# A change to a kernel

A Trainium2 kernel in raw Bass. Each change is traced through the code before it is run; then its result is given, and at the end why.

## The inputs

From the reference program:

~~~python
D_MODEL = 1024
BATCH = 1
SEQ = 256
DEPTH = 1
DEC_BATCH = 1
DEC_SEQ = 1024
PAST_LEN = 128
D_MIX = D_MODEL
POOL_WIDTH = D_MIX // 2
POOL_WINDOWS = (2, 4, 8, 16)
POOL_GROUP = POOL_WIDTH // len(POOL_WINDOWS)
MLSTM_WIDTH = D_MIX - POOL_WIDTH
MLSTM_HEADS = 4
MLSTM_HEAD_DIM = MLSTM_WIDTH // MLSTM_HEADS
CHUNK = 128
N_GATE_COLS = 4 * MLSTM_HEADS
OFF_POOL = 0
OFF_Q = OFF_POOL + POOL_WIDTH
OFF_K = OFF_Q + MLSTM_WIDTH
OFF_V = OFF_K + MLSTM_WIDTH
OFF_O = OFF_V + MLSTM_WIDTH
OFF_G = OFF_O + MLSTM_WIDTH
P_IN = OFF_G + N_GATE_COLS
N_GROUPS = 4
EXPERTS_PER_GROUP = 8
N_EXPERTS = N_GROUPS * EXPERTS_PER_GROUP
TOP_K_INNER = 2
D_EXPERT = D_MODEL // 2
MOE_BLOCK = 128
EPS = 1e-6
kernel_name = "hymba_pool_mlstm_hmoe_encoder"
_drawn_inputs = setup_inputs
def setup_inputs(seed: int = 0) -> dict:
    key = jax.random.key(seed)
    ks = jax.random.split(key, 20)
    f32 = jnp.float32
    nrm = lambda k, shape, s: jax.random.normal(k, shape, f32) * s
    H = MLSTM_HEADS
    i_bias = nrm(ks[6], (DEPTH, 2 * H), 0.1)
    f_bias = jnp.tile(jnp.linspace(3.0, 6.0, H, dtype=f32), 2)[None, :] + nrm(ks[7], (DEPTH, 2 * H), 0.1)
    return {
        "x_prompt": nrm(ks[0], (BATCH, SEQ, D_MODEL), 1.0),
        "x_sample": nrm(ks[1], (DEC_BATCH, DEC_SEQ, D_MODEL), 1.0),
        "norm1_g": 1.0 + nrm(ks[2], (DEPTH, D_MODEL), 0.05),
        "w_in": nrm(ks[3], (DEPTH, D_MODEL, P_IN), D_MODEL ** -0.5),
        "pool_w": nrm(ks[4], (DEPTH, len(POOL_WINDOWS), POOL_GROUP, POOL_GROUP), POOL_GROUP ** -0.5),
        "pool_scale": 1.0 + nrm(ks[5], (DEPTH, POOL_WIDTH), 0.1),
        "gate_b": jnp.concatenate([i_bias, f_bias], axis=-1),
        "head_norm_g": 1.0 + nrm(ks[8], (DEPTH, MLSTM_WIDTH), 0.05),
        "w_out": nrm(ks[9], (DEPTH, D_MIX, D_MODEL), D_MIX ** -0.5),
        "norm2_g": 1.0 + nrm(ks[10], (DEPTH, D_MODEL), 0.05),
        "router_group_w": nrm(ks[11], (DEPTH, D_MODEL, N_GROUPS), D_MODEL ** -0.5),
        "router_group_b": nrm(ks[12], (DEPTH, N_GROUPS), 0.01),
        "router_expert_w": nrm(ks[13], (DEPTH, D_MODEL, N_GROUPS, EXPERTS_PER_GROUP), D_MODEL ** -0.5),
        "router_expert_b": nrm(ks[14], (DEPTH, N_GROUPS, EXPERTS_PER_GROUP), 0.01),
        "expert_w_gate": nrm(ks[15], (DEPTH, N_EXPERTS, D_MODEL, D_EXPERT), D_MODEL ** -0.5),
        "expert_w_up": nrm(ks[16], (DEPTH, N_EXPERTS, D_MODEL, D_EXPERT), D_MODEL ** -0.5),
        "expert_w_down": nrm(ks[17], (DEPTH, N_EXPERTS, D_EXPERT, D_MODEL), D_EXPERT ** -0.5),
        "final_norm_g": 1.0 + nrm(ks[18], (D_MODEL,), 0.05),
    }
def setup_inputs(seed=0):
    import zlib
    import numpy as np
    out = dict(_drawn_inputs(seed))
    spreads = {}
    factors = {'router_group_b': 3.399, 'router_expert_b': 3.554}
    for name, (base, spread) in spreads.items():
        noise = np.random.default_rng([zlib.crc32(name.encode()), seed]).standard_normal(out[name].shape)
        drawn = base * np.exp(spread * noise) if base else spread * noise
        out[name] = __import__('jax').numpy.asarray(drawn.astype(out[name].dtype))
    for name, factor in factors.items():
        out[name] = (out[name] * factor).astype(out[name].dtype)
    return out
~~~

## The kernel

This version passes the check below. Parts that the changes do not touch are left out, as marked.

~~~python
from contextlib import ExitStack
import numpy as np
import concourse.bass as bass
from concourse import mybir
F32 = mybir.dt.float32
F32R = mybir.dt.float32r
BF16 = mybir.dt.bfloat16
I32 = mybir.dt.int32
ALU = mybir.AluOpType
ACT = mybir.ActivationFunctionType
AX = mybir.AxisListType
P = 128
KB = 1024
EPS = 1e-6
MASKED = -1e30
def build(nc, x_prompt, x_sample, norm1_g, w_in, pool_w, pool_scale, gate_b, head_norm_g, w_out,
          norm2_g, router_group_w, router_group_b, router_expert_w, router_expert_b,
          expert_w_gate, expert_w_up, expert_w_down, final_norm_g, y_prompt, y_sample):
    S0, D = x_prompt.shape[1:]
    S1 = x_sample.shape[1]
    T = S0 + S1
    NT = T // P
    C0 = S0 // P
    KD = D // P
    NG = pool_w.shape[1]
    WINDOWS = (2, 4, 8, 16)
    H = head_norm_g.shape[1] // P
    PW, MW = NG * P, H * P
    GR = router_group_w.shape[2]
    EPG = router_expert_w.shape[3]
    E = GR * EPG
    F = expert_w_gate.shape[3]
    KF = F // P
    NL = GR + E
    CAP = T
# ... lines 36 to 41 stand in the diff
    ogate_dram = nc.dram_tensor("ogateT", (MW, T), F32).ap()
    rows_dram = nc.dram_tensor("gate_rows", (NT, H // 2, 4, 2, P), F32).ap()
    units_dram = nc.dram_tensor("mlstm_units", (NT, H // 2, P, 5, 2, P), F32).ap()
# ... lines 45 to 48 left out
    def at(name, off, shape, dt):
        return nc.alloc_sbuf_tensor_at(name, shape, dt, offset=off)
    def const(name, shape, dt=F32):
        size = int(np.prod(shape[1:])) * (2 if dt == BF16 else 4)
        off = top[0]
        top[0] += (size + 31) // 32 * 32
        return at(name, off, shape, dt)
    ident = const("ident", [P, P])
# ... lines 57 to 70 left out
    rowval = const("rowval", [P, 2, NT], I32)
# ... lines 72 to 77 left out
    slot_i = const("slot_i", [P, NT, 2], I32)
    ROWS = top[0]
    inter_rows = const("inter_rows", [P, T])
    negm_rows = const("negm_rows", [P, T])
    mixf = at("mixf", ROWS, [P, 2, KD, P], F32)
    rt = at("rt", ROWS + 8 * KB, [P, 512], F32)
    sentinel = at("sentinel", ROWS, [80, E * CAP // 80], I32)
    mprev = const("mprev", [64, NT])
    mlast = const("mlast", [64, NT])
    rgs = const("rgs", [P, NT, GR])
# ... lines 88 to 94 stand in the diff
    xT_lo = at("xT_lo", X0 + 40 * KB, [P, KD, T], F32R)
    W0 = X0 + 80 * KB
    w_hi = at("w_hi", W0, [P, 4, KD, P], F32R)
    w_lo = at("w_lo", W0 + 16 * KB, [P, 4, KD, P], F32R)
    w_st = at("w_st", W0 + 32 * KB, [P, 2, KD, P], F32)
    Q0 = W0 + 40 * KB
# ... lines 101 to 111 left out
    g1_b = at("g1_b", A0 + 20 * KB, [P, D], F32)
# ... lines 113 to 117 left out
    END = V0 + 8 * KB
# ... lines 119 to 133 left out
    N_FAR = 4
# ... lines 135 to 143 left out
    def cbuf(name, shape, dt=F32):
# ... lines 145 to 151 left out
    x1 = at("x1", END - 4 * NT * D, [P, NT, D], F32)
    g2_b = at("g2_b", X0 + 72 * KB, [P, D], F32)
# ... lines 154 to 157 left out
    def mbuf(name, shape, dt=F32):
# ... lines 159 to 161 left out
    NST, NRG = 12, 6
    gx = mbuf("gx", [P, 2, D])
    yo = mbuf("yo", [P, 2, D])
    sg = mbuf("sg", [P, F])
    hh = mbuf("hh", [P, F])
    e_st = mbuf("e_st", [P, NST, 2, 512])
# ... lines 168 to 172 left out
    ht_lo = mbuf("ht_lo", [P, 2, KF, P], F32R)
    rows_to = mbuf("rows_to", [P, NT * E + 1], I32)
# ... lines 175 to 183 stand in the diff
    ctx = ExitStack()
    with ctx:
# ... lines 186 to 192 stand in the diff
        small_done, first_load = sem("small_done"), sem("first_load")
        pool_step, consts_done, bias_zero, edges_done, gate_slot_zero = (
            sem(n) for n in ("pool_step", "consts_done", "bias_zero", "edges_done", "gate_slot_zero"))
        sq_done, root_done, xn_done, xt_ready, xhi_done, xlo_done = (
            sem(n) for n in ("sq_done", "root_done", "xn_done", "xt_ready", "xhi_done", "xlo_done"))
        pads_zero, whi_done, wlo_done, proj_ready, act_took, gates_took, v_took = (
            sem(n) for n in ("pads_zero", "whi_done", "wlo_done", "proj_ready", "act_took", "gates_took", "v_took"))
        pooled, mixer_ready, ev_full = sem("pooled"), sem("mixer_ready"), sem("ev_full")
        g_abs, g_exp, g_ln, rows_ready, turned, dec_ready, cols_done, v_ones, inter_done, rows_out = (
            sem(n) for n in ("g_abs", "g_exp", "g_ln", "rows_ready", "turned", "dec_ready", "cols_done", "v_ones",
                             "inter_done", "rows_out"))
        blk_in = [sem(f"blk_in{i}") for i in range(5)]
        blk_out = [sem(f"blk_out{i}") for i in range(5)]
        masked, kq_ready, wgt_done, s_done = (sem(n) for n in ("masked", "kq_ready", "wgt_done", "s_done"))
        tile_in = [sem(f"tile_in{i}") for i in range(NT)]
        num_ready, kv_ready, rdn_done, state_done, h_done = (
            sem(n) for n in ("num_ready", "kv_ready", "rdn_done", "state_done", "h_done"))
# ... lines 210 to 216 stand in the diff
                             "mixhi_done", "mixlo_done"))
        out_ready, x1_done, x1root_done, xn2_done, x1T_ready, x1T_done, logits_ready, logits_taken = (
            sem(n) for n in ("out_ready", "x1_done", "x1root_done", "xn2_done", "x1T_ready", "x1T_done", "logits_ready",
                             "logits_taken"))
        xn2_out = [sem(f"xn2_out{i}") for i in range(2)]
        list_out = [sem(f"list_out{i}") for i in range(2)]
        chosen_done, rank_ready, slots_done, count_ready, rounds_done, wexp_done = (
            sem(n) for n in ("chosen_done", "rank_ready", "slots_done", "count_ready", "rounds_done", "wexp_done"))
        e_load = [sem(f"e_load{i}") for i in range(NST)]
        first_rows, later_rows = sem("first_rows"), sem("later_rows")
        gx_load = [sem(f"gx_load{i}") for i in range(2)]
        ehi_done, elo_done, piece_used, no_row, gx_zero, ext_ready, exhi_done, exlo_done = (
            sem(n) for n in ("ehi_done", "elo_done", "piece_used", "no_row", "gx_zero",
                             "ext_ready", "exhi_done", "exlo_done"))
        sg_done, h_ready, ht_ready, hthi_done, htlo_done, y_left, y_right, row_picked, row_placed = (
# ... lines 232 to 238 stand in the diff
        U, G, U_LAST, O, K, Q, VV = 0, NG - 1, NG, NG + 1, NG + 1 + H, NG + 1 + 2 * H, NG + 1 + 3 * H
# ... lines 240 to 291 left out
            return step not in (C0 - 1, NT - 1)
        def states_kept(n):
            return sum(carries(m // 2) for m in range(n))
        def unit_sem(n):
            return n if n < N_FAR else N_FAR + (n - N_FAR) % 4
        def unit_signals(n):
            return 32 if n < N_FAR else 16
        def units_signalled(i, upto=NU):
            return sum(unit_signals(n) for n in range(upto) if unit_sem(n) == i)
        def complete_after(t):
            return 2 * (C0 if t < C0 else max(t, NT - 1 + C0 - t) + 1)
        order = sorted(range(NT), key=complete_after)
# ... lines 304 to 325 left out
        def slot_loads(i, b):
            return 8 * i + 16 - 8 * b
# ... lines 328 to 332 left out
        def gu_piece(i, c):
            if isinstance(i, int) and i == 0:
                return c, c, c % NRG, 1
            return 12 * i - 4 + c, (8 + c) % NST, (2 + c) % NRG, i + c // 4
# ... lines 337 to 341 left out
        def _(sp):
            def slice_in(m):
# ... lines 344 to 353 left out
                c = COL[first] + (m - first) * P
# ... lines 355 to 361 stand in the diff
                (wpool[:, :, :], pool_w[0].rearrange("g c e -> c g e")),
# ... lines 363 to 366 left out
                (g2_cols[:, :], norm2_g[0].rearrange("(p k) -> p k", k=KD)),
                (rbias[:, 0:GR], router_group_b[0:1, :].broadcast_to([P, GR])),
                (rbias[:, GR:NL], router_expert_b[0:1].rearrange("a g e -> a (g e)").broadcast_to([P, E])),
            ):
                sp.dma_start(dst, src).then_inc(consts_in, 16)
# ... lines 372 to 387 left out
            def block_in(i):
# ... lines 389 to 399 left out
                rows = rows_dram[ck, pair, :, :, :]
                for tile, first, stop in stages[st]:
                    n = min(stop, 4) - first
                    sp.dma_start(tile[:, 0:n, :, :].rearrange("p j h n -> p (j h n)"),
                                 rows[first:first + n, :, :].rearrange("j h n -> (j h n)").unsqueeze(0)
                                 .broadcast_to([P, n * 2 * P])).then_inc(blk_in[st], 16)
# ... lines 406 to 412 left out
            def unit_load(n):
                step, d, ck = unit(n)
                if n >= N_FAR + 4:
                    sp.wait_ge(num_ready, n - 3)
                    wait(sp, kv_ready, states_kept(n - 3))
                arrived = tile_in[unit_sem(n)]
                first, stop = (WGT_B, KEY_B + 1) if d else (WGT_F, QI_F + 1)
                parts = 2 * (stop - first)
                src = units_dram[ck, :, :, first:stop, :, :].rearrange("b p j h n -> p b (j h) n")
                if n < N_FAR:
                    for pair in range(H // 2):
                        t = 2 * n + pair
                        sp.dma_start(first_units[:, 0:parts, t * P:(t + 1) * P], src[:, pair, :, :]).then_inc(arrived, 16)
                    return
                sp.dma_start(units[(n - N_FAR) % 4][:, :, 0:parts, :], src).then_inc(arrived, 16)
# ... lines 428 to 480 left out
                        mixer_in(i)
# ... lines 482 to 488 stand in the diff
                x_again(i)
            def piece_in(piece, src, d2):
                number, slot, _, _ = piece
                wait(sp, elo_done, number - NST + 1)
                dst = e_st[:, slot, :, :]
# ... lines 494 to 524 left out
            n_half = load_half_steps(sp)
            with sp.Fori(2, n_half) as j:
                step(2 * j)
                step(2 * j + 1)
# ... lines 529 to 542 stand in the diff
        def _(pool):
            def x_in_tile(t):
# ... lines 545 to 550 left out
            pool.memset(ident[:, :], 0.0).then_inc(pool_step, 1)
# ... lines 552 to 571 left out
            pool.iota(rowval[:, :, :], pattern=[[T, 2], [P, NT]], base=0, channel_multiplier=1).then_inc(consts_done, 1)
            pool.iota(sentinel[:, :], pattern=[[0, E * CAP // 80 // P], [1, P]], base=2 * T,
                      channel_multiplier=0).then_inc(pool_step, 1)
            pool.iota(ramp_i[:, 0:EPG], pattern=[[-1, EPG]], base=EPG, channel_multiplier=0).then_inc(pool_step, 1)
            pool.iota(ramp_i[:, EPG:EPG + E], pattern=[[1, E]], base=0, channel_multiplier=0).then_inc(pool_step, 1)
# ... lines 577 to 589 stand in the diff
                    logw = stage_part(stage_of(i), WGT_B if d else WGT_F)
                    ins = pool.affine_select(out=logw, in_=logw, compare_op=ALU.is_ge, fill=MASKED, base=0,
                                             pattern=[[0, 2], [sign, P]], channel_multiplier=-sign)
                ins.then_inc(masked, 1)
            def entries_out(i):
                pool.wait_ge(slots_done, i + 1)
                for k in range(2):
                    pool.indirect_dma_start(
                        out=list_dram, out_offset=bass.IndirectOffsetOnAxis(ap=slot_i[:, i, k:k + 1], axis=0),
                        in_=rowval[:, k, order[i]:order[i] + 1], in_offset=None).then_inc(list_out[i % 2], 16)
# ... lines 600 to 611 left out
            def rows_in(i, b):
                wait(pool, ext_ready, i - 1)
                if isinstance(i, int):
                    rows = rows_to[:, i:i + 1]
                else:
                    pool.tensor_copy(row_of[:, b:b + 1], rows_to[:, bass.ds(i, 1)]).then_inc(row_picked, 1)
                    pool.wait_ge(row_picked, i - 4)
                    pool.sem_inc(pool_past, 1)
                    rows = row_of[:, b:b + 1]
                pool.indirect_dma_start(
                    out=gx[:, b, :], out_offset=None, in_=xn2_dram,
                    in_offset=bass.IndirectOffsetOnAxis(ap=rows, axis=0),
                    bounds_check=2 * T - 1, oob_is_err=False).then_inc(gx_load[b], 16)
            def rows_out(i, b):
                pool.wait_ge(y_left, i + 1)
                pool.wait_ge(y_right, i + 1)
                pool.tensor_copy(row_to[:, b:b + 1], rows_to[:, bass.ds(i, 1)]).then_inc(row_placed, 1)
                pool.wait_ge(row_placed, i + 1)
                pool.sem_inc(pool_past, 1)
# ... lines 631 to 655 stand in the diff
                (a_hi, a_lo), (b_hi, b_lo) = a, b
                pe.matmul(out, a_hi, b_hi, start=start, stop=False)
# ... lines 658 to 661 left out
            def x_transposes(t):
# ... lines 663 to 665 left out
                for k in range(KD):
                    last = pe.transpose(psum[:, 4 + 2 * (t % 2) + k // 4, (k % 4) * P:(k % 4 + 1) * P],
# ... lines 668 to 673 left out
            def mix_pooled(g):
# ... lines 675 to 677 left out
                for s in range(len(SEGS)):
# ... lines 679 to 684 left out
                    for col, seq, m in parts:
                        first = pos[seq] + a + col - (S0 if seq else 0)
                        last = pe.matmul(out[:, col:col + m], wpool[:, g, :], u_ext[:, g, first:first + m],
# ... lines 688 to 706 left out
            for n, (kind, m, s) in enumerate(proj):
# ... lines 708 to 711 left out
                for k in range(KD):
                    last = product3(psum[:, n % 4, 0:length], (w_hi[:, m % 4, k, :], w_lo[:, m % 4, k, :]),
# ... lines 714 to 721 left out
                if kind == "o" and n + 1 < NPROJ and proj[n + 1][0] == "k":
                    pe.wait_ge(ev_full, place["a", NG - 1, 2] + 1)
                    pe.wait_ge(rows_ready, 1)
                    for c in range(NT):
                        for kind, row in enumerate((g_m, g_i, g_b)):
                            o = (c % 3) * 108 + kind * 36
                            last = pe.transpose(psum[:, 4 + c // 3, o:o + 36], row[0:36, c * P:(c + 1) * P],
                                                ident[0:36, 0:36])
                    last.then_inc(turned, 1)
                    for r in range(2 * H):
                        last = pe.matmul(psum[:, 7, 256 + r * NT:256 + (r + 1) * NT], one_row(32 * (r // H) + r % H), mlast[:, :],
                                         start=True, stop=True)
                    last.then_inc(dec_ready, 1)
            for t in range(NT):
# ... lines 736 to 741 left out
                for k in range(KD):
                    tok = slice(t * P, (t + 1) * P)
                    last = product3(psum[:, n % 4, :], (xT_hi[:, k, tok], xT_lo[:, k, tok]),
                                    (w_hi[:, :, k, :], w_lo[:, :, k, :]), k == 0, k == KD - 1)
                last.then_inc(proj_ready, 1)
            def unit_rows(n):
                step, d, ck = unit(n)
                pe.wait_ge(tile_in[unit_sem(n)], units_signalled(unit_sem(n), n + 1))
                if n >= 2:
                    pe.wait_ge(h_done, n - 1)
                    wait(pe, state_done, states_kept(n - 1))
                for h in range(H):
# ... lines 754 to 756 left out
                    last = pe.matmul(out, unit_part(n, h), v[:, ck, h, :], start=from_zero(step), stop=True)
                last.then_inc(num_ready, 1)
                for h in range(H):
                    keys = unit_part(n, 2 * H + h) if d else kT[:, h, ck * P:(ck + 1) * P]
                    if carries(step):
                        last = pe.matmul(psum[:, 4 * (n % 2) + 2 + h // 2, (h % 2) * (P + 1):(h % 2 + 1) * (P + 1)],
# ... lines 763 to 765 left out
            def h_transposes(i):
# ... lines 767 to 769 left out
                for k in range(H):
                    last = pe.transpose(psum[:, 4 if i else 2, k * P:(k + 1) * P],
# ... lines 772 to 850 left out
            def gate_up(i, b):
                pe.wait_ge(exlo_done, i + 1)
                wait(pe, h_ready, i)
                for c in range(8):
                    number, _, r, _ = gu_piece(i, c)
                    pe.wait_ge(elo_done, number + 1)
                    for kk in range(2):
                        k = 2 * (c // 2) + kk
                        last = product3(psum[:, c % 2, :], (ex_hi[:, b, k, :], ex_lo[:, b, k, :]),
                                        (e_hi[:, r, kk, :], e_lo[:, r, kk, :]), k == 0, k == KD - 1)
                    last.then_inc(piece_used, 1)
            def down(piece, i, b, turned=None):
# ... lines 863 to 865 left out
                for c in range(4):
                    number, _, r, _ = piece(c)
                    pe.wait_ge(elo_done, number + 1)
                    for half in range(2):
                        last = product3(psum[:, 4 + half, :], (ht_hi[:, b, c, :], ht_lo[:, b, c, :]),
                                        (e_hi[:, r, half, :], e_lo[:, r, half, :]), c == 0, c == 3)
                    last.then_inc(piece_used, 1)
                    if turned is not None and c == 1:
                        h_turn(turned)
            def h_turn(i):
                pe.wait_ge(h_ready, i + 1)
                for k in range(KF):
                    last = pe.transpose(psum[:, 6, k * P:(k + 1) * P], hh[:, k:F:KF], ident[:, :])
                last.then_inc(ht_ready, 1)
            def step(i, b):
                gate_up(i, b)
# ... lines 882 to 887 stand in the diff
            step(1, 1)
            step(2, 0)
            step(3, 1)
            n_half = load_half_steps(pe)
            with pe.Fori(2, n_half) as j:
# ... lines 893 to 897 left out
        def _(act):
            steps = [0]
            def link(ins):
                steps[0] += 1
                ins.then_inc(act_step, 1)
                act.wait_ge(act_step, steps[0])
# ... lines 904 to 1146 left out
            n_half = load_half_steps(act)
# ... lines 1148 to 1150 left out
            last_i = 2 * n_half - 1
            for c in range(4):
                hi_part(last_piece(last_i, c))
                if c == 0:
# ... lines 1155 to 1164 stand in the diff
        def _(dve):
            steps = [0]
            def link(ins):
                steps[0] += 1
                ins.then_inc(dve_step, 1)
                dve.wait_ge(dve_step, steps[0])
            def w_part(m):
                dve.wait_ge(whi_done, m + 1)
                dve.tensor_tensor(w_lo[:, m % 4, :, :], w_st[:, m % 2, :, :], w_hi[:, m % 4, :, :].bitcast(F32),
                                  ALU.subtract).then_inc(wlo_done, 1)
            def x_part(t):
                dve.wait_ge(xhi_done, t + 1)
                b = 4 + 2 * (t % 2)
                for half in range(2):
                    k = slice(4 * half, 4 * half + 4)
                    ins = dve.tensor_tensor(xT_lo[:, k, t * P:(t + 1) * P],
                                            psum[:, b + half, :].rearrange("p (k n) -> p k n", k=4),
                                            xT_hi[:, k, t * P:(t + 1) * P].bitcast(F32), ALU.subtract)
                ins.then_inc(xlo_done, 1)
            dve.memset(epsc[:, :], EPS)
            dve.memset(onec[:, :], 1.0).then_inc(small_done, 1)
# ... lines 1186 to 1192 stand in the diff
                if t >= 2:
                    dve.wait_ge(xt_ready, t - 1)
                dve.scalar_tensor_tensor(out=xn[:, t % 2, :], in0=x_in[:, t % 3, :], scalar=stat[:, 1, t:t + 1],
                                         in1=g1_b[:, :], op0=ALU.mult, op1=ALU.mult).then_inc(xn_done, 1)
# ... lines 1197 to 1260 left out
            def gate_rows_stabilised():
# ... lines 1262 to 1267 left out
                for a, b in ((0, S0), (S0, T)):
                    ins = dve.tensor_tensor_scan(g_m[:, a:b], g_b[:, a:b], g_e[:, a:b], 0.0, ALU.add, ALU.max)
                link(ins)
                m_end = ends(g_m)
# ... lines 1272 to 1278 stand in the diff
                                              op0=ALU.mult, op1=ALU.subtract))
                link(dve.tensor_tensor(chunked(g_f), chunked(g_e), per_chunk(mlast), ALU.subtract))
# ... lines 1281 to 1284 left out
                dve.tensor_tensor(mlast[:, :], mprev[:, :], mlast[:, :], ALU.subtract).then_inc(rows_ready, 1)
# ... lines 1286 to 1396 left out
            def residual(i):
# ... lines 1398 to 1400 left out
                x1_t = x1[:, t, :].rearrange("p (a n) -> p a n", a=2)
                dve.tensor_tensor(x1_t, x1_t, two(2 * b), ALU.add).then_inc(x1_done, 1)
            def second_norm(i):
                b, t = i % 2, order[i]
                dve.wait_ge(x1root_done, i + 1)
                link(dve.reciprocal(stat[:, 3, i:i + 1], stat[:, 3, i:i + 1]))
# ... lines 1407 to 1413 stand in the diff
            gtop, gr, etop, er, etop2 = (rt[:, 52 + i:53 + i] for i in range(5))
            eq, oh_g, oh_e = rt[:, 60:68], rt[:, 68:72], rt[:, 72:88]
            esel, esel2 = rt[:, 88:96], rt[:, 96:104]
            emask, both, prod, rank = rt[:, 128:160], rt[:, 160:224], rt[:, 224:288], rt[:, 288:320]
            slot_f = rt[:, 320:322]
# ... lines 1419 to 1465 left out
            for t in range(NT + 1):
# ... lines 1467 to 1478 left out
                if t + 4 < NT:
# ... lines 1480 to 1496 stand in the diff
                    k = slice(4 * half, 4 * half + 4)
                    ins = dve.tensor_tensor(ex_lo[:, b, k, :], psum[:, 2 + half, :].rearrange("p (k n) -> p k n", k=4),
                                            ex_hi[:, b, k, :].bitcast(F32), ALU.subtract)
                ins.then_inc(exlo_done, 1)
            def ht_lo_part(i, b):
                dve.wait_ge(hthi_done, i + 1)
                dve.tensor_tensor(ht_lo[:, b, :, :], psum[:, 6, :].rearrange("p (k n) -> p k n", k=KF),
                                  ht_hi[:, b, :, :].bitcast(F32), ALU.subtract).then_inc(htlo_done, 1)
            def y_half(i, b, whole):
# ... lines 1506 to 1515 stand in the diff
                if not split:
                    lo_part(gu_piece(i, 2))
                if not isinstance(i, int) or i >= 2:
                    y_half(i - 2, b, down_piece(i - 1, 3)[0] + 1)
                for c in range(max(split, 3), 8):
# ... lines 1521 to 1527 stand in the diff
                lo_part(gu_piece(0, c))
            dve.memset(rows_to[:, NT * E:NT * E + 1], 2 * T).then_inc(no_row, 1)
            for c in range(2, 6):
                if c == 5:
# ... lines 1532 to 1545 stand in the diff
            with dve.Fori(2, n_half) as j:
                step(2 * j, 0)
                step(2 * j + 1, 1)
            last_i = 2 * n_half - 1
            for c in range(4):
                lo_part(last_piece(last_i, c))
# ... lines 1552 to 1575 stand in the diff
def kernel(**inputs):
    import numpy as _np
# ... lines 1578 to 1591 left out
~~~

## The check

Each version is built for the chip and then run in the instruction-level simulator with its race detector on. The run must end, and the outputs must be finite and agree with the reference within bounds. A version can fail by a data race, a semaphore race, a deadlock, NaN or inf, wrong values, a read of memory that it has not written, or a refusal by the build. The simulator fills memory that was never written with NaN and refuses most reads of bytes that still belong to an earlier tile.

## Change 1, to the kernel above

~~~diff
--- before.py
+++ after.py
@@ -36,6 +36,7 @@
     SEGS = [(0, 512), (512, 512), (1024, 256)]
     assert (NT, KD, NG, H, KF, E) == (10, 8, 4, 4, 4, 32) and D == 1024
     xn2_dram = nc.dram_tensor("xn2_scratch", (2 * T, D), F32).ap()
+    w_dram = nc.dram_tensor("entry_weights", (2 * T, 1), F32).ap()
     y_dram = nc.dram_tensor("expert_rows", (2 * T + P, D), F32).ap()
     list_dram = nc.dram_tensor("row_lists", (CAP * E, 1), I32).ap()
     pooled_dram = nc.dram_tensor("pooledT", (PW, T), F32).ap()
@@ -88,7 +89,7 @@
     rd21 = const("rd21", [P, NT])
     wts = const("wts", [P, 4, NT])
     chosen = const("chosen", [P, NT, E], BF16)
-    half_steps = const("half_steps", [1, 4], I32)
+    half_steps = const("half_steps", [P, 4], I32)
     R0 = (top[0] + 63) // 64 * 64
     X0 = R0
     xT_hi = at("xT_hi", X0, [P, KD, T], F32R)
@@ -175,9 +176,14 @@
     row_of = mbuf("row_of", [P, 2], I32)
     row_to = mbuf("row_to", [P, 2], I32)
     assert m_off[0] <= END - 4 * NT * D
-    gf_b = at("gf_b", X0, [P, D], F32)
-    f_y = at("f_y", X0 + 4 * KB, [P, NT, 2, D], F32)
-    f_sq = at("f_sq", X0 + (4 + 8 * NT) * KB, [P, D], F32)
+    w_rows = at("w_rows", ROWS, [2 * NT, P], F32)
+    w_row = at("w_row", ROWS + KB, [P, 2], F32)
+    slot_e = at("slot_e", ROWS + KB + 64, [P, NT, 2], I32)
+    in_last = at("in_last", ROWS + KB + 192, [P, NT, 2], F32)
+    last_key = at("last_key", ROWS + KB + 320, [P, NT, 2], F32)
+    last_min = at("last_min", ROWS + KB + 448, [P, NT], F32)
+    rest_rows = at("rest_rows", ROWS + KB + 512, [P, NT, 2], I32)
+    last_rows = at("last_rows", ROWS + KB + 640, [P, NT], I32)
     psum = nc.alloc_psum_tensor("psum", [P, 8, 512], F32)
     def two(i):
         return psum[:, i:i + 2, :]
@@ -186,7 +192,7 @@
         ctx.enter_context(nc.allow_non_contiguous_dma(reason="one word to a partition"))
         def sem(name):
             return ctx.enter_context(nc.semaphore(name))
-        consts_in, g1_in, list_set, rw_done = sem("consts_in"), sem("g1_in"), sem("list_set"), sem("rw_done")
+        consts_in, norms_in, table_set, rw_done = sem("consts_in"), sem("norms_in"), sem("table_set"), sem("rw_done")
         x_load = [sem(f"x_load{i}") for i in range(3)]
         w_load = [sem(f"w_load{i}") for i in range(2)]
         ev_out = [sem(f"ev_out{i}") for i in range(4)]
@@ -210,7 +216,6 @@
         wo_load = [sem(f"wo_load{i}") for i in range(2)]
         wohi_done, wolo_done = sem("wohi_done"), sem("wolo_done")
         c_in = [sem(f"c_in{i}") for i in range(2)]
-        g2_in = sem("g2_in")
         xc_in = [sem(f"xc_in{i}") for i in range(2)]
         hsum_done, hss_done, hroot_done, hrecip_done, hn_done, hT_ready, mixf_done, mixhi_done, mixlo_done = (
             sem(n) for n in ("hsum_done", "hss_done", "hroot_done", "hrecip_done", "hn_done", "hT_ready", "mixf_done",
@@ -232,7 +237,9 @@
             sem(n) for n in ("sg_done", "h_ready", "ht_ready", "hthi_done", "htlo_done", "y_left", "y_right",
                              "row_picked", "row_placed"))
         y_out = [sem(f"y_out{i}") for i in range(2)]
-        f_out, gf_in, f_sum, f_root, f_done = sem("f_out"), sem("gf_in"), sem("f_sum"), sem("f_root"), sem("f_done")
+        f_out, f_root, f_done = sem("f_out"), sem("f_root"), sem("f_done")
+        weights_step = sem("weights_step")
+        factor_in = [sem(f"factor_in{i}") for i in range(2)]
         pool_past = sem("pool_past")
         dve_step, act_step = sem("dve_step"), sem("act_step")
         block = ctx.enter_context(nc.Block())
@@ -355,7 +362,7 @@
                 sp.dma_start(w_st[:, m % 2, :, :],
                              w_in[0, :, c:c + P].rearrange("(p k) n -> p k n", k=KD)).then_inc(w_load[m % 2], 16)
             sp.dma_start(x_in[:, 0, :], tokens(0, x_prompt, x_sample)).then_inc(first_load, 16)
-            sp.dma_start(g1_b[:, :], norm1_g[0:1, :].broadcast_to([P, D])).then_inc(g1_in, 16)
+            sp.dma_start(g1_b[:, :], norm1_g[0:1, :].broadcast_to([P, D])).then_inc(norms_in, 16)
             slice_in(0)
             slice_in(1)
             for dst, src in (
@@ -482,7 +489,7 @@
             sp.wait_ge(h_done, NU)
             sp.wait_ge(state_done, states_kept(NU))
             x_again(0)
-            sp.dma_start(g2_b[:, :], norm2_g[0:1, :].broadcast_to([P, D])).then_inc(g2_in, 16)
+            sp.dma_start(g2_b[:, :], norm2_g[0:1, :].broadcast_to([P, D])).then_inc(norms_in, 16)
             x_again(1)
             for i in range(2, NT):
                 mixer_in(i)
@@ -529,14 +536,11 @@
             last = 2 * n_half - 1
             for c in range(4):
                 down_in(last_piece(last, c), last, c)
-            for b in range(2):
-                sp.wait_ge(y_out[b], 16 * n_half)
-            sp.dma_start(gf_b[:, :], final_norm_g.rearrange("(a d) -> a d", a=1).broadcast_to([P, D])).then_inc(gf_in, 16)
-            for t in range(NT):
-                for k in range(2):
-                    sp.dma_start(f_y[:, t, k, :], y_dram[k * T + t * P:k * T + (t + 1) * P, :]).then_inc(tile_in[t], 16)
-            for t in range(NT):
-                sp.wait_ge(f_done, t + 1)
+            sp.wait_ge(elo_done, gu_piece(last, 4)[0] + 1)
+            sp.dma_start(e_st[:, gu_piece(0, 0)[1], :, :].rearrange("p a n -> p (a n)"),
+                         final_norm_g.rearrange("(a d) -> a d", a=1).broadcast_to([P, D])).then_inc(norms_in, 16)
+            for i, t in enumerate(order):
+                sp.wait_ge(f_done, i + 1)
                 sp.dma_start(tokens(t, y_prompt, y_sample), x1[:, t, :]).then_inc(f_out, 16)
             sp.wait_ge(f_out, 16 * NT)
         @block.gpsimd
@@ -577,13 +581,13 @@
             pool.wait_ge(pool_step, 6)
             pool.tensor_copy(ramp[:, :], ramp_i[:, 0:EPG]).then_inc(consts_done, 1)
             pool.tensor_copy(ebase[:, :], ramp_i[:, EPG:EPG + E]).then_inc(consts_done, 1)
-            pool.dma_start(list_dram.rearrange("(q n) a -> q (n a)", q=80), sentinel[:, :]).then_inc(list_set, 16)
+            pool.dma_start(list_dram.rearrange("(q n) a -> q (n a)", q=80), sentinel[:, :]).then_inc(table_set, 16)
             for i, (kind, c, s) in enumerate(ring):
                 a, n = SEGS[s]
                 dram = ogate_dram if kind == "o" else pooled_dram
                 pool.wait_ge(ev_full, i + 1)
                 pool.dma_start(dram[c * P:(c + 1) * P, a:a + n], ev[:, i % 4, 0:n]).then_inc(ev_out[i % 4], 16)
-            pool.wait_ge(list_set, 16)
+            pool.wait_ge(table_set, 16)
             for i in range(NB):
                 pool.wait_ge(blk_in[stage_of(i)], stage_signals(stage_of(i), i + 1))
                 for d, sign in enumerate((1, -1)):
@@ -631,25 +635,64 @@
                 pool.indirect_dma_start(
                     out=y_dram, out_offset=bass.IndirectOffsetOnAxis(ap=row_to[:, b:b + 1], axis=0),
                     in_=yo[:, b, :], in_offset=None, bounds_check=2 * T - 1, oob_is_err=False).then_inc(y_out[b], 16)
+            def weights_in(i, b):
+                rows = rows_to[:, i:i + 1] if isinstance(i, int) else row_of[:, b:b + 1]
+                pool.indirect_dma_start(
+                    out=w_row[:, b:b + 1], out_offset=None, in_=w_dram,
+                    in_offset=bass.IndirectOffsetOnAxis(ap=rows, axis=0),
+                    bounds_check=2 * T - 1, oob_is_err=False).then_inc(factor_in[b], 16)
+            def add_rows(i, rows, earlier):
+                arrived = tile_in[order[i]]
+                if earlier:
+                    pool.wait_ge(arrived, units_signalled(order[i]) + 16 * earlier)
+                pool.indirect_dma_start(
+                    out=x1[:, order[i], :], out_offset=None, in_=y_dram,
+                    in_offset=bass.IndirectOffsetOnAxis(ap=rows, axis=0), compute_op=ALU.add,
+                    bounds_check=2 * T - 1, oob_is_err=False).then_inc(arrived, 16)
             pool.wait_ge(gx_zero, 1)
             pool.wait_ge(first_rows, 16)
             rows_in(0, 0)
             rows_in(1, 1)
+            pool.wait_ge(weights_step, 3)
+            pool.dma_start(w_dram.rearrange("(q p) a -> q (p a)", p=P), w_rows[:, :]).then_inc(table_set, 16)
             pool.wait_ge(no_row, 1)
             pool.wait_ge(later_rows, 16)
             rows_in(2, 0)
+            pool.wait_ge(table_set, 32)
+            weights_in(0, 0)
+            weights_in(1, 1)
             rows_in(3, 1)
             rows_out(0, 0)
+            weights_in(2, 0)
+            weights_in(3, 1)
             rows_in(4, 0)
             rows_out(1, 1)
+            weights_in(4, 0)
             n_half = load_half_steps(pool)
             with pool.Fori(2, n_half) as j:
                 rows_in(2 * j + 1, 1)
                 rows_out(2 * j - 2, 0)
+                weights_in(2 * j + 1, 1)
                 rows_in(2 * j + 2, 0)
                 rows_out(2 * j - 1, 1)
+                weights_in(2 * j + 2, 0)
             rows_out(2 * n_half - 2, 0)
+            pool.wait_ge(weights_step, 4)
+            pool.wait_ge(y_out[1], 16 * n_half - 16)
+            pool.sem_inc(pool_past, 1)
+            pool.wait_ge(y_out[0], 16 * n_half)
+            pool.sem_inc(pool_past, 1)
+            for i in range(NT):
+                add_rows(i, rest_rows[:, i, 0:1], 0)
+            for i in range(2):
+                add_rows(i, rest_rows[:, i, 1:2], 1)
             rows_out(2 * n_half - 1, 1)
+            for i in range(2, NT):
+                add_rows(i, rest_rows[:, i, 1:2], 1)
+            pool.wait_ge(y_out[1], 16 * n_half)
+            pool.sem_inc(pool_past, 1)
+            for i in range(NT):
+                add_rows(i, last_rows[:, i:i + 1], 2)
         @block.tensor
         def _(pe):
             def product3(out, a, b, start, stop):
@@ -882,6 +925,9 @@
                 ex_transposes(i + 1, 1 - b)
                 down(lambda c: down_piece(i, c), i - 1, 1 - b, turned=i)
             ex_transposes(0, 0)
+            pe.wait_ge(weights_step, 1)
+            pe.transpose(psum[0:2 * NT, 7, 0:P], wts[:, 0:2, :].rearrange("p k t -> p (k t)"),
+                         ident[:, :]).then_inc(weights_step, 1)
             gate_up(0, 0)
             ex_transposes(1, 1)
             h_turn(0)
@@ -1155,10 +1201,11 @@
                     y_half(last_i - 1, 0, down_piece(last_i, 3)[0] + 1)
             y_half(last_i, 1, last_piece(last_i, 3)[0] + 1)
             for t in range(NT):
-                act.wait_ge(f_sum, t + 1)
+                act.wait_ge(tile_in[order[t]], units_signalled(order[t]) + 48)
                 if t >= 1:
                     act.wait_ge(f_root, t)
-                link(act.activation(f_sq[:, :], x1[:, t, :], ACT.Square, accum_out=wts[:, 2, t:t + 1]))
+                link(act.activation(e_st[:, gu_piece(0, 1)[1], :, :].rearrange("p a n -> p (a n)"), x1[:, order[t], :], ACT.Square,
+                                    accum_out=wts[:, 2, t:t + 1]))
                 act.activation(wts[:, 3, t:t + 1], wts[:, 2, t:t + 1], ACT.Sqrt, bias=epsc[:, :],
                                scale=1.0 / D).then_inc(f_root, 1)
         @block.vector
@@ -1186,7 +1233,7 @@
             for first, width in ((0, 8), (pos[0] + S0, 8), (pos[1] + S1, 8)):
                 ins = dve.memset(u_ext[:, :, first:first + width], 0.0)
             ins.then_inc(pads_zero, 1)
-            dve.wait_ge(g1_in, 16)
+            dve.wait_ge(norms_in, 16)
             for t in range(NT):
                 dve.wait_ge(root_done, t + 2)
                 link(dve.reciprocal(stat[:, 1, t:t + 1], stat[:, 1, t:t + 1]))
@@ -1272,7 +1319,7 @@
                 for a, b in ((0, C0), (C0, NT)):
                     dve.tensor_tensor(mprev[:, a + 1:b], m_end[:, a:b - 1], b_end[:, a:b - 1], ALU.add)
                 link(dve.tensor_copy(mlast[:, :], m_end))
-                dve.wait_ge(list_set, 16)
+                dve.wait_ge(table_set, 16)
                 by_direction(lambda r, o, i: dve.tensor_scalar(negm_rows[r, o], g_m[r, i], -1.0, None, ALU.mult))
                 dve.tensor_tensor(chunked(g_i), per_chunk(mprev), chunked(g_m), ALU.subtract)
                 link(dve.scalar_tensor_tensor(out=g_b[:, :], in0=g_f[:, :], scalar=-1.0, in1=g_m[:, :],
@@ -1407,7 +1454,7 @@
                 if i >= 2:
                     dve.wait_ge(xn2_out[b], 32 * (i // 2))
                 if i == 0:
-                    dve.wait_ge(g2_in, 16)
+                    dve.wait_ge(norms_in, 32)
                 dve.scalar_tensor_tensor(out=xn2[:, b, :], in0=x1[:, t, :], scalar=stat[:, 3, i:i + 1],
                                          in1=g2_b[:, :], op0=ALU.mult, op1=ALU.mult).then_inc(xn2_done, 1)
             lg, el = rt[:, 16:16 + GR], rt[:, 16 + GR:16 + NL]
@@ -1480,17 +1527,37 @@
                     head_reciprocal(t + 4, t + 4, t + 5)
             list_rows(NT - 1)
             dve.wait_ge(count_ready, 1)
-            link(dve.tensor_reduce(rt[0:1, 330:331], psum[0:1, 7, 128:128 + E], AX.X, ALU.max))
-            link(dve.tensor_scalar(half_steps[0:1, 1:2], rt[0:1, 330:331], -1.0, None, ALU.add))
-            link(dve.tensor_scalar(half_steps[0:1, 2:3], half_steps[0:1, 1:2], 7, None, ALU.logical_shift_right))
-            dve.tensor_scalar(half_steps[0:1, 0:1], half_steps[0:1, 2:3], 4, None,
+            link(dve.tensor_reduce(rt[:, 330:331], psum[:, 7, 128:128 + E], AX.X, ALU.max))
+            link(dve.tensor_scalar(half_steps[:, 1:2], rt[:, 330:331], -1.0, None, ALU.add))
+            link(dve.tensor_scalar(half_steps[:, 2:3], half_steps[:, 1:2], 7, None, ALU.logical_shift_right))
+            dve.tensor_scalar(half_steps[:, 0:1], half_steps[:, 2:3], 4, None,
                               ALU.logical_shift_left).then_inc(rounds_done, 1)
             dve.wait_ge(wexp_done, 1)
             dve.tensor_scalar(wts[:, 1, :], rd21[:, :], 1.0, None, ALU.add)
             link(dve.tensor_reduce(wts[:, 0, :], rgs[:, :, :], AX.X, ALU.add))
             link(dve.tensor_tensor(wts[:, 2, :], wts[:, 0, :], wts[:, 1, :], ALU.mult))
             link(dve.reciprocal(wts[:, 0, :], wts[:, 2, :]))
-            link(dve.tensor_tensor(wts[:, 1, :], wts[:, 0, :], rd21[:, :], ALU.mult))
+            dve.tensor_tensor(wts[:, 1, :], wts[:, 0, :], rd21[:, :], ALU.mult).then_inc(weights_step, 1)
+            link(dve.memset(w_row[:, :], 0.0))
+            def weights_out():
+                dve.wait_ge(weights_step, 2)
+                dve.tensor_copy(w_rows[:, :], psum[0:2 * NT, 7, 0:P]).then_inc(weights_step, 1)
+            def entry_tables():
+                first_slot = rt[:, 331:332]
+                dve.tensor_scalar(first_slot, half_steps[:, 2:3], float(E * P), None, ALU.mult)
+                link(dve.tensor_scalar(slot_e[:, :, :], slot_i[:, :, :], E - 1, None, ALU.bitwise_and))
+                link(dve.tensor_scalar(last_key[:, :, :], slot_e[:, :, :], float(E - 1), None, ALU.is_equal))
+                link(dve.scalar_tensor_tensor(out=in_last[:, :, :], in0=slot_i[:, :, :], scalar=first_slot,
+                                              in1=last_key[:, :, :], op0=ALU.is_ge, op1=ALU.mult))
+                for i in range(NT):
+                    entries = rowval[:, :, order[i]]
+                    dve.scalar_tensor_tensor(out=rest_rows[:, i, :], in0=in_last[:, i, :], scalar=2.0 * T, in1=entries,
+                                             op0=ALU.mult, op1=ALU.add)
+                    ins = dve.scalar_tensor_tensor(out=last_key[:, i, :], in0=in_last[:, i, :], scalar=-2.0 * T, in1=entries,
+                                                   op0=ALU.mult, op1=ALU.add)
+                link(ins)
+                link(dve.tensor_reduce(last_min[:, :], last_key[:, :, :], AX.X, ALU.min))
+                dve.tensor_scalar(last_rows[:, :], last_min[:, :], 2.0 * T, None, ALU.add).then_inc(weights_step, 1)
             def ex_lo_part(i, b):
                 dve.wait_ge(exhi_done, i + 1)
                 for half in range(2):
@@ -1506,10 +1573,12 @@
                 dve.wait_ge(piece_used, whole)
                 wait(dve, y_out[b], outs_before(i, b))
                 dve.tensor_copy(yo[:, b, 512:1024], psum[:, 5, :]).then_inc(y_right, 1)
-            def hidden(i):
+            def hidden(i, b):
                 dve.wait_ge(sg_done, i + 1)
+                dve.wait_ge(factor_in[b], slot_loads(i, b))
                 wait(dve, ht_ready, i)
-                dve.tensor_tensor(hh[:, :], psum[:, 1, :], sg[:, :], ALU.mult).then_inc(h_ready, 1)
+                dve.scalar_tensor_tensor(out=hh[:, :], in0=psum[:, 1, :], scalar=w_row[:, b:b + 1], in1=sg[:, :],
+                                         op0=ALU.mult, op1=ALU.mult).then_inc(h_ready, 1)
             def step(i, b, split=0):
                 for c in range(split, 2):
                     lo_part(gu_piece(i, c))
@@ -1521,7 +1590,7 @@
                     lo_part(gu_piece(i, c))
                 for c in range(4):
                     lo_part(down_piece(i, c))
-                hidden(i)
+                hidden(i, b)
                 ex_lo_part(i + 1, 1 - b)
                 ht_lo_part(i, b)
             for c in range(2):
@@ -1532,14 +1601,16 @@
                     dve.wait_ge(xn2_out[0], 32 * (NT // 2))
                 lo_part(gu_piece(0, c))
             ex_lo_part(0, 0)
+            weights_out()
             for c in range(6, 8):
                 lo_part(gu_piece(0, c))
             for c in range(4):
                 lo_part(gu_piece(1, c))
-            hidden(0)
+            hidden(0, 0)
             ex_lo_part(1, 1)
             ht_lo_part(0, 0)
             step(1, 1, split=4)
+            entry_tables()
             step(2, 0)
             step(3, 1)
             n_half = load_half_steps(dve)
@@ -1552,24 +1623,17 @@
                 if c == 0:
                     y_half(last_i - 1, 0, down_piece(last_i, 3)[0] + 1)
             y_half(last_i, 1, last_piece(last_i, 3)[0] + 1)
-            def final_sum(t):
-                dve.wait_ge(tile_in[t], 32 + units_signalled(t))
-                link(dve.scalar_tensor_tensor(out=x1[:, t, :], in0=f_y[:, t, 0, :], scalar=wts[:, 0, t:t + 1],
-                                              in1=x1[:, t, :], op0=ALU.mult, op1=ALU.add))
-                dve.scalar_tensor_tensor(out=x1[:, t, :], in0=f_y[:, t, 1, :], scalar=wts[:, 1, t:t + 1],
-                                         in1=x1[:, t, :], op0=ALU.mult, op1=ALU.add).then_inc(f_sum, 1)
             def final_norm(t):
                 dve.wait_ge(f_root, t + 1)
                 link(dve.reciprocal(wts[:, 3, t:t + 1], wts[:, 3, t:t + 1]))
                 if t == 0:
-                    dve.wait_ge(gf_in, 16)
-                dve.scalar_tensor_tensor(out=x1[:, t, :], in0=x1[:, t, :], scalar=wts[:, 3, t:t + 1],
-                                         in1=gf_b[:, :], op0=ALU.mult, op1=ALU.mult).then_inc(f_done, 1)
-            for t in range(NT + 1):
-                if t < NT:
-                    final_sum(t)
-                if t >= 1:
-                    final_norm(t - 1)
+                    dve.wait_ge(norms_in, 48)
+                x1_t = x1[:, order[t], :]
+                dve.scalar_tensor_tensor(out=x1_t, in0=x1_t, scalar=wts[:, 3, t:t + 1],
+                                         in1=e_st[:, gu_piece(0, 0)[1], :, :].rearrange("p a n -> p (a n)"),
+                                         op0=ALU.mult, op1=ALU.mult).then_inc(f_done, 1)
+            for t in range(NT):
+                final_norm(t)
 _INS = ["x_prompt", "x_sample", "norm1_g", "w_in", "pool_w", "pool_scale", "gate_b", "head_norm_g", "w_out",
         "norm2_g", "router_group_w", "router_group_b", "router_expert_w", "router_expert_b",
         "expert_w_gate", "expert_w_up", "expert_w_down", "final_norm_g"]
~~~

### Trace

1. The diff in order.
 - New DRAM `w_dram` (2T,1); `half_steps` grows to [P,4].
 - `gf_b`, `f_y`, `f_sq` go. `w_rows`, `w_row`, `slot_e`, `in_last`, `last_key`, `last_min`, `rest_rows`, `last_rows` sit at ROWS to ROWS+1704.
 - `g1_in`, `g2_in`, `gf_in` become `norms_in`; `list_set` becomes `table_set`; `weights_step` and `factor_in` are new.
 - SP's tail loads the final gain into `e_st` slot 0.
 - Pool gains `weights_in`, `add_rows` and the `w_dram` store.
 - PE transposes `wts` into bank 7.
 - ACT squares into `e_st` slot 1.
 - DVE gains `weights_out`, `entry_tables` and a weighted `hidden`, and loses `final_sum`.

2. Space. `w_rows` takes 512 bytes, `w_row` 1024..1032, `slot_e` 1088..1168, `in_last` 1216..1296, `last_key` 1344..1424, `last_min` 1472..1512, `rest_rows` 1536..1616, `last_rows` 1664..1704. None overlap, and `rt` starts at 8192. They cover `inter_rows` and `mixf`. DVE is the first writer, after its own `mixf` work (`mixlo_done`), so the old data is finished with. `half_steps` takes 16 bytes per partition, as before.

3. Merged semaphores. `norms_in` gets its second 16 only after SP's `h_done` wait, which follows DVE's wait for 16. The third follows `elo_done`, which follows DVE's wait for 32. `table_set` goes 16 to 32 after `weights_step` 3, past both waits for 16. `weights_step`: DVE 1, PE 2, DVE 3, DVE 4, one chain. No wait can be met by a mixture.

4. Weight table. `wts[:,0:2,:]` flattens to column k*10+t; the transpose gives [20,128], stored at (k*10+t)*128+p = k*T+t*128+p, exactly `rowval`'s value. The removed `final_sum` used `wts[:,0,t]` with true tile t, so the indexing holds. Bank 7: DVE's count read precedes `weights_step` 1, and expert work uses banks 0 to 6. The copy waits for 2, so no collision.

5. `half_steps` on all partitions: does `psum[:, 7, 128:160]` hold the count in all 128? The count matmul is among left-out lines. Nothing printed shows a one-row output, so this stays open.

6. `w_row`. The memset is linked before `weights_step` 3, so skipped sentinel rows read 0 or an older finite weight. `slot_loads(0,0)`=16, (1,1)=16, (2,0)=32, (3,1)=32, matching one DMA per use. Can a gather overwrite a weight in use? `weights_in(3,1)` follows `rows_out(0,0)`, needing `y_right`>=1; `y_half(0)` lies in DVE step 2, after `hidden(1)`. In the loop, `weights_in(2j+1)` follows `y_right`>=2j-1, issued in step 2j after `hidden(2j-1)`; `weights_in(2j+2)` follows step 2j+1's y half, after `hidden(2j)`. The last, for 2*n_half, likewise follows `hidden(2*n_half-2)`. Closed for `w_row`.

7. `row_of`. `weights_in(5,1)` takes its offsets from `row_of[:,1]`; `rows_in(7,1)` overwrites that by `pool.tensor_copy`. Its waits are `ext_ready`>=6, and before it `y_right`>=4 from `rows_out(3,1)`. `y_half(3)` is in DVE step 5, before `hidden(5)`, which is what waits for `factor_in[1]`. So the gather's completion is not ordered before the copy. The offsets are consumed while Pool generates descriptors (the Trainium skill, DMA: Bandwidth & Descriptors, puts that on the GpSimd cores), about a step earlier. If the detector charges the offset read to the transfer, this is a race; if to the Pool instruction, it is not. The riskiest spot so far.

8. Start-up cycle? Pool waits for `weights_step` 3 after `rows_in(0)`, `rows_in(1)`. DVE reaches `weights_out` after `ex_lo_part(0,0)`, needing only gather 0; PE transposes before `gate_up(0,0)`. Then `hidden(0,0)` needs `weights_in(0,0)`, which needs `no_row` (already set), `later_rows`, and `ext_ready`>=1. By then DVE has 12 pieces done. Where SP issues `later_rows` is left out. No printed cycle. Later trips: `weights_in(4,0)` needs `y_half(1)` from step 3, before `hidden(4)`; `weights_in(5,1)` needs step 4. No cycle.

9. `entry_tables`. `first_slot` is rounds-1 times 4096. `ebase` is 0..31, so the low five bits of a slot name the expert. The last step, 2*n_half-1, is expert 31 of the last round, the `in_last` condition. For an entry inside, rest row = entry+2560, out of bounds and skipped; last row = (entry-2560)+2560. With neither k inside, the minimum is >=0 and the result >=2560, skipped. Both k cannot name the same expert. `first_slot` is unlinked before the linked `slot_e`, but the completion of that later DVE instruction orders it; `last_key` is rewritten only after `in_last` is linked. Values stay below 2^24, so fp32 is exact.

10. Final adds. Before the rest adds Pool waits `y_out[1]`>=16*n_half-16 and `y_out[0]`>=16*n_half: every step but the last has landed, and the last scatter is not issued, so the counts are unambiguous. That scatter may overlap rest adds, but it writes only the entries the table excludes. Each tile's three accumulates are separated by base+16 and base+32, as the skill's rule on accumulating DMAs wants. The last adds follow `y_out[1]`>=16*n_half. Bases: `units_signalled(8)` and (9) are 0, the others complete totals.

11. Tail buffers. Slot 0's last piece is number 12*last = `gu_piece(last,4)`, and SP waits for its `elo_done`. Later pieces take slots 1 to 11. Slot 1's last DVE read precedes the last `y_right`, which precedes the adds ACT awaits at base+48. `final_norm` writes x1 after `f_root`, so after ACT's read; SP stores after `f_done`. `order[t]` is used alike by ACT, DVE and SP.

12. Operands. `hidden` has one PSUM tensor, one SBUF tensor and a [P,1] scalar; bitwise and is on int32; accumulation is on the Pool queue. All are legal.

13. Weighing. No certain fault appears. The riskiest new access is the reuse of `row_of` under `weights_in`, held only by Pool reading offsets as it generates descriptors; next come the count's partition span and the unseen `later_rows` position. For the y rows, the line that closes the overlap is `in_last`. The forecast is a pass, with a data race as the main alternative.

Verdict before the run: it passes the check (chance of passing: 69 in 100).

### Result

The version failed with a data race.

~~~text
RaceCondition: Single-core race (core 0)
WRITE(row_of_144) without proper synchronization with prior op READ(row_of_144) that updates factor_in1 to 48, but this WRITE only waited on factor_in1 >= 32.
Prior Instruction I-1233 :  PL DMACopy out=[dt.float32@w_row_147_set+1:[[2, 128], [1, 1]]] in=[dt.float32@entry_weights_set:[[1, 2560], [1, 1]], dt.int32@row_of_144_set+1:[[2, 128], [1, 1]], R[Pool_val_2559_1231]] queue=qPoolDynamic mode=Copy oob_is_err=False cce_op=AluOpType.bypass single_packet=False ant_dge_precooked=False  update:S[factor_in1]+=16
Current Instruction I-1201 :  PL TensorCopy out=[dt.int32@row_of_144_set+1:[[2, 128], [1, 1]]] in=[dt.int32@rows_to_143_set:R[Pool_tmp_1206][[321, 128], [1, 1]]]  update:S[row_picked]++1
~~~

## Trying a fix

Step 7 found this fault. I-1233 is `weights_in(5,1)`, which raises `factor_in1` to 48; I-1201 is the `row_of` copy of `rows_in(7,1)`, ordered only behind 32. A repair needs Pool to await the previous same-slot gather before copying; waiting right after issue would delay `rows_in` needlessly.

~~~diff
--- before.py
+++ after.py
@@ -619,4 +619,5 @@
                     rows = rows_to[:, i:i + 1]
                 else:
+                    pool.wait_ge(factor_in[b], slot_loads(i - 2, b))
                     pool.tensor_copy(row_of[:, b:b + 1], rows_to[:, bass.ds(i, 1)]).then_inc(row_picked, 1)
                     pool.wait_ge(row_picked, i - 4)
~~~

For `rows_in(7,1)` the new wait is `slot_loads(5,1)` = 48, and for `rows_in(6,0)` it is `slot_loads(4,0)` = 48. Each counted gather is already issued on Pool, so no cycle appears, and the next increment follows the wait. The remaining risk is the tail, which the stopped run never reached: the rest adds read `y_dram` beside the last scatter, and the detector may treat the two as overlapping. A pass is more likely. Chance of passing: 74 in 100.

The patched version stopped with an error in the simulator.

~~~text
RuntimeError: Attempt to update semaphore #160 tile_in0 in software dma but it must start at 0 and instead its value is 32
~~~

### A second try, on top of the first

The run shows the `row_of` race gone; a fault it hid now appears. `add_rows(0, ...)` has the Pool queue raise `tile_in0`, but SP's unit load had left it at 32: `unit_signals(0)` is 32. A software DMA's semaphore must stand at 0 when that path first uses it. The slip is `arrived = tile_in[order[i]]`, and it recurs for tiles 1 to 7. `unit_sem` yields only 0 to 7, so `tile_in[8]` and `tile_in[9]` are unused by SP since the change removed the SP loads. A repair needs semaphores that only Pool DMAs raise, with counts that stay unambiguous when shared. Five tiles to a semaphore make each round 80: a second add waits for 80, a third for 160, ACT for 240. Reuse avoids ten more semaphores.

~~~diff
--- before.py
+++ after.py
@@ -644,7 +644,7 @@
                     bounds_check=2 * T - 1, oob_is_err=False).then_inc(factor_in[b], 16)
             def add_rows(i, rows, earlier):
-                arrived = tile_in[order[i]]
+                arrived = tile_in[8 + i // 5]
                 if earlier:
-                    pool.wait_ge(arrived, units_signalled(order[i]) + 16 * earlier)
+                    pool.wait_ge(arrived, 80 * earlier)
                 pool.indirect_dma_start(
                     out=x1[:, order[i], :], out_offset=None, in_=y_dram,
@@ -1203,5 +1203,5 @@
             y_half(last_i, 1, last_piece(last_i, 3)[0] + 1)
             for t in range(NT):
-                act.wait_ge(tile_in[order[t]], units_signalled(order[t]) + 48)
+                act.wait_ge(tile_in[8 + t // 5], 240)
                 if t >= 1:
                     act.wait_ge(f_root, t)
~~~

Both semaphores start at 0 and only Pool raises them. Each wait counts every add of its group's earlier rounds, and any further increment comes from an add issued after those rounds landed, so no mixture satisfies it. Pool issues all counted adds before waiting, so no cycle forms. The untested part remains the overlap of the last scatter with the rest adds on `y_dram`, where the detector could object; the tail's values are also unproven. Chance of passing: 73 in 100.

The patched version passed the check.

The pass bears out both repairs together; it was not run on a chip. The new `row_of` wait cures the race, and the Pool adds now use semaphores that start at 0, though "unused" for `tile_in[8]` and `tile_in[9]` rests partly on left-out lines. The grouping orders more than needed: a tile's second add waits for five first adds, and ACT waits for all fifteen of a group, so the tile-by-tile overlap is given up.

## Why change 1 failed

The deciding rule comes from the message: an indirect DMA holds its offset operand until its completion increment. Before the change the gather into `gx` was the reader of `row_of`, and it presumably kept to this through the `ext_ready` wait.

Harm on a chip is unclear. The skill's DMA page has GpSimd cores compute the descriptors. If offsets are read then, the overwrite likely comes too late to hurt, but that timing is not established here.

The second fault has its own rule, in the second message and on that page: a semaphore that a software DMA raises must be 0 at its first use by a software DMA. Before the change SP alone, in the printed lines, issued the DMAs on `tile_in`, so its final loads could count on from the unit loads.

The trace in hindsight. Step 7 rightly noted that "the gather's completion is not ordered before the copy". It left open which instruction is charged with the offset read, and step 13 forecast a pass on that unverified alternative. The missing wait should have ranked as the likely failure.

Step 10 found the totals of `tile_in` complete and asked only whether the counts were unambiguous. It did not ask which queue had raised the semaphores before Pool took them over, and the second run stopped on exactly that.

Its other judgement stands under the check: the patched version issues `rows_out(2 * n_half - 1, 1)` after twelve rest adds, of which only the first adds of the tiles on `tile_in[8]` have been waited for (80), so seven may still be in flight, and it passed. That overlap rests on the rows that `in_last` separates.

To carry over. When a new indirect DMA reuses an existing offset buffer, check that the buffer's next writer is ordered after that DMA's own completion count, on the same queue too. When a semaphore passes from one kind of DMA queue to another, check its value at the new queue's first use as well as the totals.
